# A change to a kernel

A Trainium2 kernel in raw Bass. Each change is traced through the code before it is run; then its result is given, and at the end why.

## The inputs

From the reference program:

~~~python
D_MODEL = 1024
BATCH = 1
SEQ = 256
DEPTH = 1
DEC_BATCH = 8
DEC_SEQ = 1
PAST_LEN = 2048
PAGE_SIZE = 128
D_MIX = D_MODEL
D_ATTN = D_MIX // 2
D_CONV = D_MIX - D_ATTN
HEAD_DIM = 64
N_HEADS = D_ATTN // HEAD_DIM
CONV_W = 3
MOBA_BLOCK = 256
MOBA_TOPK = 3
D_FF = 2816
FFN_CONV_W = 3
Q_CHUNK = 16
LN_EPS = 1e-5
DEEPNORM_ALPHA = (2.0 * DEPTH) ** 0.25
DEEPNORM_BETA = (8.0 * DEPTH) ** -0.25
D_IN_PROJ = 3 * D_ATTN + 3 * D_CONV
SPLITS = (D_ATTN, 2 * D_ATTN, 3 * D_ATTN, 3 * D_ATTN + D_CONV, 3 * D_ATTN + 2 * D_CONV)
kernel_name = "hymba_moba_shortconv_convffn_deepnorm_step"
_drawn_inputs = setup_inputs
def setup_inputs(seed: int = 0) -> dict:
    key = jax.random.key(seed)
    ks = jax.random.split(key, 20)
    n_pages = PAST_LEN // PAGE_SIZE
    n_phys = (DEC_BATCH * n_pages * 5) // 4
    f32 = jnp.float32
    x_prompt = jax.random.normal(ks[0], (BATCH, SEQ, D_MODEL), f32)
    x_sample = jax.random.normal(ks[1], (DEC_BATCH, DEC_SEQ, D_MODEL), f32)
    cache_k = jax.random.normal(ks[2], (DEPTH, n_phys, PAGE_SIZE, N_HEADS, HEAD_DIM), f32)
    cache_v = jax.random.normal(ks[3], (DEPTH, n_phys, PAGE_SIZE, N_HEADS, HEAD_DIM), f32) * DEEPNORM_BETA
    state_conv = jax.random.normal(ks[4], (DEPTH, DEC_BATCH, CONV_W - 1, D_CONV), f32)
    state_ffn_conv = jax.random.normal(ks[5], (DEPTH, DEC_BATCH, FFN_CONV_W - 1, 2 * D_FF), f32) * DEEPNORM_BETA
    page_table = jax.random.permutation(ks[6], n_phys)[:DEC_BATCH * n_pages].reshape(DEC_BATCH, n_pages).astype(jnp.int32)
    col_scale = jnp.concatenate([jnp.ones((2 * D_ATTN,), f32), jnp.full((D_ATTN,), DEEPNORM_BETA, f32),
                                 jnp.ones((3 * D_CONV,), f32)])
    w_in = jax.random.normal(ks[7], (DEPTH, D_MODEL, D_IN_PROJ), f32) * D_MODEL ** -0.5 * col_scale
    w_conv = jax.random.normal(ks[8], (DEPTH, CONV_W, D_CONV), f32) * CONV_W ** -0.5
    w_out = jax.random.normal(ks[9], (DEPTH, D_MIX, D_MODEL), f32) * D_MIX ** -0.5 * DEEPNORM_BETA
    ln1_g = 1.0 + 0.02 * jax.random.normal(ks[10], (DEPTH, D_MODEL), f32)
    ln1_b = 0.02 * jax.random.normal(ks[11], (DEPTH, D_MODEL), f32)
    w_ffn_up = jax.random.normal(ks[12], (DEPTH, D_MODEL, 2 * D_FF), f32) * D_MODEL ** -0.5 * DEEPNORM_BETA
    w_ffn_conv = jax.random.normal(ks[13], (DEPTH, FFN_CONV_W, 2 * D_FF), f32) * FFN_CONV_W ** -0.5
    w_ffn_down = jax.random.normal(ks[14], (DEPTH, D_FF, D_MODEL), f32) * D_FF ** -0.5 * DEEPNORM_BETA
    ln2_g = 1.0 + 0.02 * jax.random.normal(ks[15], (DEPTH, D_MODEL), f32)
    ln2_b = 0.02 * jax.random.normal(ks[16], (DEPTH, D_MODEL), f32)
    return {"x_prompt": x_prompt, "x_sample": x_sample, "cache_k": cache_k, "cache_v": cache_v,
            "state_conv": state_conv, "state_ffn_conv": state_ffn_conv, "page_table": page_table,
            "w_in": w_in, "w_conv": w_conv, "w_out": w_out, "ln1_g": ln1_g, "ln1_b": ln1_b,
            "w_ffn_up": w_ffn_up, "w_ffn_conv": w_ffn_conv, "w_ffn_down": w_ffn_down,
            "ln2_g": ln2_g, "ln2_b": ln2_b}
def setup_inputs(seed=0):
    import zlib
    import numpy as np
    out = dict(_drawn_inputs(seed))
    spreads = {}
    factors = {'ln1_g': 7.962, 'ln1_b': 7.743, 'ln2_g': 8.131, 'ln2_b': 8.153}
    for name, (base, spread) in spreads.items():
        noise = np.random.default_rng([zlib.crc32(name.encode()), seed]).standard_normal(out[name].shape)
        drawn = base * np.exp(spread * noise) if base else spread * noise
        out[name] = __import__('jax').numpy.asarray(drawn.astype(out[name].dtype))
    for name, factor in factors.items():
        out[name] = (out[name] * factor).astype(out[name].dtype)
    return out
~~~

## The kernel

This version passes the check below. Parts that the changes do not touch are left out, as marked.

~~~python
from contextlib import ExitStack
import numpy as np
import concourse.bass as bass
from concourse import mybir
ALU = mybir.AluOpType
ACT = mybir.ActivationFunctionType
AX = mybir.AxisListType
F32 = mybir.dt.float32
F32R = mybir.dt.float32r
I32 = mybir.dt.int32
P = 128
D = 1024
KT = D // P
NPR = 256
NS = 8
R = NPR + NS
NH, DH = 8, 64
DA = NH * DH
NPAGE, PAGE = 16, 128
NBLK = 8
TOPK = 3
PAST = NPAGE * PAGE
FF = 2816
FT = FF // P
ALPHA = 2.0 ** 0.25
EPS = 1e-5
ZW = 2 + NPR + 3 * NS
UW = ZW - 2
TAIL = NPR - 2
NTAIL = R - TAIL
GP = 4
SLOTS = NPAGE // GP
GD = GP - 1
FAR = 1.0e30
BIG = -1.0e30
STATE_ROWS = 2 * NS
STACK = STATE_ROWS + 3
def build(nc, x_prompt, x_sample, cache_k, cache_v, state_conv, state_ffn_conv, page_table,
# ... lines 39 to 50 left out
    with ctx:
        def sb(name, shape, dt=F32):
            return ctx.enter_context(nc.sbuf_tensor(name, shape, dt))[:]
        def sem(name):
            return ctx.enter_context(nc.semaphore(name))
# ... lines 56 to 64 left out
        rows = sb("rows", [P, 2, D])
        srows = sb("srows", [P, D])
        stT = sb("stT", [P, 48, STACK])
        lnr = sb("lnr", [16, P])
        lnT = sb("lnT", [P, 16])
        xsP = sb("xsP", [P, KT, 32])
        attention_mem = nc.sbuf_base - KT * 32 * 4
        T = sb("T", [P, NS, NPAGE + 1, NH])
# ... lines 73 to 76 left out
        OM = sb("OM", [P, 2, DA])
# ... lines 78 to 89 left out
        KV = sb("KV", [P, SLOTS * GP * DA])
# ... lines 91 to 118 left out
        w2 = [KV[:, s * FT * P:(s + 1) * FT * P] for s in range(2)]
        Z = KV[:, 2 * FT * P:2 * FT * P + 4 * ZW].rearrange("p (s n) -> p s n", s=4)
        U = KV[:, 2 * FT * P + 4 * ZW:2 * FT * P + 8 * ZW].rearrange("p (s n) -> p s n", s=4)
        uprows = sb("uprows", [2 * FT, NTAIL, P])
        def at(name, offset, shape):
            return nc.alloc_sbuf_tensor_at(name, shape, F32R, offset=offset)[:]
        unit = FT * P * 4
        whi = [at("whi0", wring_mem, [P, FT * P]), at("whi1", attention_mem, [P, FT * P])]
        wlo = [at("wlo0", wring_mem + unit, [P, FT * P]), at("wlo1", attention_mem + unit, [P, FT * P])]
        x1h = at("x1h", attention_mem + 2 * unit, [P, KT, R])
        assert attention_mem + 2 * unit + KT * R * 4 <= attention_end
        x1l = at("x1l", qk_mem + FT * R * 4, [P, KT, R])
        fh = at("fh", zbuf_mem, [P, FT, R])
        fl = at("fl", qk_mem, [P, FT, R])
        ftmp = sb("ftmp", [P, 2, R])
        rT = xT
        x1T = catT
# ... lines 136 to 139 left out
        ps = ctx.enter_context(nc.psum_tensor("ps", [P, 8, 512], F32))[:]
# ... lines 141 to 163 left out
        s_kused, s_vused = sem("k_slot_used"), sem("v_slot_used")
# ... lines 165 to 190 left out
        s_b1, s_x1 = sem("x1_ps"), sem("x1_ready")
        s_wu = [sem(f"w_up_landed{i}") for i in range(2)]
        s_hi, s_lo = sem("weights_high"), sem("weights_low")
        s_x1h, s_x1l = sem("x1_high"), sem("x1_low")
        s_fh, s_fs = sem("f_high"), sem("f_split")
        s_u, s_uz = sem("up_product"), sem("up_copied")
        s_zs = sem("up_states")
        s_c1 = sem("conv_steps")
        s_cv = sem("up_convolved")
        s_si = sem("silu_ready")
        s_f = sem("f_ready")
        s_utps, s_ut = sem("up_tail_ps"), sem("up_tail_rows")
        s_wd = [sem(f"w_down_landed{i}") for i in range(2)]
        s_dn, s_r2 = sem("down_product"), sem("residual2")
# ... lines 205 to 208 left out
        def states(t, n):
            return t[:, n, 0:STATE_ROWS].rearrange("p (b k) -> p b k", k=2)
        def tap(t, n, k):
            return t[:, n, STATE_ROWS + k:STATE_ROWS + k + 1]
        def new_cols(z):
            return z[:, NPR + 4:ZW:3]
        block = ctx.enter_context(nc.Block())
        @block.sync
        def _(sp):
# ... lines 218 to 222 left out
            def page_ids(b, first=0, n=NPAGE):
                return nc.values_load_multi_w_load_instructions(
                    pt[0:1, bass.ds(b * NPAGE + first, n)], engines=[mybir.EngineType.SP],
                    min_val=0, max_val=n_phys - 1)[1]
            def load(pages, ids, dst, landed):
                for g in range(GP):
                    sp.dma_start(dst[:, g, :], pages[bass.ds(ids[g], 1)].rearrange("o t d -> (o t) d")).then_inc(landed, 16)
# ... lines 230 to 248 left out
            with sp.Fori(1, NS) as b:
                ids = page_ids(b)
                for s in range(SLOTS):
                    sp.wait_ge(s_kused, b * SLOTS + (s + 1 - SLOTS))
                    load(pages_k, ids[GP * s:], kv[:, s], s_kv[s])
            ids = page_ids(0)
# ... lines 255 to 258 left out
            for s in range(SLOTS):
                sp.wait_ge(s_kused, (NS - 1) * SLOTS + s + 1)
                load(pages_v, ids[GP * s:], kv[:, s], s_kv[s])
            with sp.Fori(1, NS // 2) as i:
                for odd in range(2):
                    ids = page_ids(2 * i + odd)
                    for s in range(SLOTS):
                        sp.wait_ge(s_vused, 8 * i + (4 * odd + s + 1 - 8))
                        load(pages_v, ids[GP * s:], values_in[odd][:, s], (s_ve, s_kv)[odd][s])
            sp.wait_ge(s_rowcp, 6)
            kvr = rows.rearrange("p r (w d) -> p r w d", w=2)
            for w, (dst, dsts) in enumerate(((k_prompt, k_sample), (v_prompt, v_sample))):
                sp.dma_start(dst[0, 0].rearrange("(r p) h d -> p r (h d)", p=P), kvr[:, :, w, :]).then_inc(s_kvo, 16)
                sp.dma_start(dsts[0].rearrange("b t h d -> (b t) (h d)"),
                             srows[0:NS, w * DA:(w + 1) * DA]).then_inc(s_kvo, 16)
            sp.wait_ge(s_vused, NS * SLOTS)
            sp.dma_start(g2, ln2_g[0].partition_broadcast(P)).then_inc(s_g2, 16)
            sp.dma_start(b2, ln2_b[0].partition_broadcast(P)).then_inc(s_g2, 16)
# ... lines 277 to 279 left out
            def load_up(u, s):
                half = w2[s][:, 0:KT * 2 * P].rearrange("p (k a n) -> p k a n", k=KT, a=2)
                for a in range(2):
                    sp.dma_start(half[:, :, a, :], wup[:, :, bass.ds(u * P + a * FF, P)]).then_inc(s_wu[s], 16)
            sp.wait_ge(s_vused, NS * SLOTS)
            for s in range(2):
                load_up(s, s)
            with sp.Fori(1, FT // 2) as j:
                for s in range(2):
                    sp.wait_ge(s_lo, 2 * j + (s - 1))
                    load_up(2 * j + s, s)
            for s in range(2):
                sp.wait_ge(s_lo, FT - 1 + s)
                sp.dma_start(w2[s].rearrange("p (k n) -> p k n", k=FT), wdown[:, :, s * P:(s + 1) * P]).then_inc(s_wd[s], 16)
            with sp.Fori(1, KT // 2) as j:
                for s in range(2):
                    sp.wait_ge(s_lo, 2 * j + (FT + s - 1))
                    sp.dma_start(w2[s].rearrange("p (k n) -> p k n", k=FT),
                                 wdown[:, :, bass.ds(j * 2 * P + s * P, P)]).then_inc(s_wd[s], 16)
            sp.wait_ge(s_ut, 3)
            sp.dma_start(ffn_conv_prompt[0, 0].rearrange("r (n f) -> n r f", f=P), uprows[:, 0:2, :]).then_inc(s_out, 16)
            sp.dma_start(ffn_conv_sample[0, :, 1, :].rearrange("b (n f) -> n b f", f=P), uprows[:, 2:NTAIL, :]).then_inc(s_out, 16)
            yp = y_prompt[0].rearrange("(r p) d -> p r d", p=P)
            for r in range(2):
                sp.wait_ge(s_y, r + 1)
                sp.dma_start(yp[:, r, :], rows[:, r, :]).then_inc(s_out, 16)
            sp.wait_ge(s_y, 3)
            sp.dma_start(y_sample.rearrange("b t d -> (b t) d"), srows[0:NS, :]).then_inc(s_out, 16)
            sp.wait_ge(s_kvo, 16 * 4)
            sp.wait_ge(s_out, 16 * 9)
        @block.gpsimd
        def _(pool):
            steps = 0
            def chain(ins):
                nonlocal steps
                steps += 1
                ins.then_inc(s_pool, 1)
                pool.wait_ge(s_pool, steps)
            nc.gpsimd.memset(xsP, 0.0).then_inc(s_pad, 1)
            nc.gpsimd.memset(ones, 1.0).then_inc(s_ones, 1)
            nc.gpsimd.memset(nhalf, -0.5).then_inc(s_zero, 1)
            nc.gpsimd.memset(Pw, 0.0).then_inc(s_zero, 1)
            nc.gpsimd.memset(cz[:, 0:2], 0.0).then_inc(s_zero, 1)
            pool.wait_ge(s_zero, 3)
            pool.wait_ge(s_std, 2)
            for t in range(4):
                pool.wait_ge(s_ze, 20 + t + 1)
                nc.gpsimd.tensor_tensor(zT[:, 20 + t, :], zT[:, 16 + t, :], zT[:, 20 + t, :], ALU.mult).then_inc(s_ch, 1)
            pool.wait_ge(s_ch, 4)
            for t in range(4):
                chain(nc.gpsimd.tensor_copy(cz[:, 2:2 + NPR], zT[:, 20 + t, 0:NPR]))
# ... lines 331 to 338 left out
                nc.gpsimd.tensor_tensor(catT[:, 4 + t, NPR:R], cu[:, NPR + 2:UW:3], zT[:, 12 + t, NPR:R],
                                        ALU.mult).then_inc(s_cvT, 1)
            pool.wait_ge(s_rowcp, 6)
            kvr = rows.rearrange("p r (w d) -> p r w d", w=2)
            with pool.Fori(0, 4) as t:
                nc.gpsimd.tensor_copy(stage[:, 0, :], zT[:, bass.ds(t, 1), 0:NPR].rearrange("p o n -> p (o n)")).then_inc(s_stg, 1)
                nc.gpsimd.tensor_copy(stage[:, 1, :], zT[:, bass.ds(t + 4, 1), 0:NPR].rearrange("p o n -> p (o n)")).then_inc(s_stg, 1)
                nc.gpsimd.tensor_copy(vstage, kvr[:, :, 1, bass.ds(t * P, P)]).then_inc(s_stg, 1)
                pool.wait_ge(s_ho, 2 * t + 2)
            pool.wait_ge(s_vused, NS * SLOTS)
            nc.gpsimd.memset(Z[:, :, 0:2], 0.0).then_inc(s_zs, 1)
            def deviations(first):
                for r in range(3):
                    n = P if r < 2 else NS
                    pool.wait_ge(s_var, first + r + 1)
                    chain(nc.gpsimd.tensor_scalar(mv[0:n, r, 1:2], mv[0:n, r, 1:2], EPS, None, ALU.add))
                    nc.gpsimd.tensor_tensor(rstd[0:n, r:r + 1], mv[0:n, r, 1:2], nhalf[0:n, :], ALU.pow).then_inc(s_rstd, 1)
            deviations(0)
            with pool.Fori(0, FT // 2) as j:
                for q in range(4):
                    pool.wait_ge(s_cv, 4 * j + (q + 1))
                    src = stT[:, bass.ds(2 * j + (q // 2 + q % 2 * FT), 1), 0:STATE_ROWS].rearrange("p o (b k) -> p (o b) k", k=2)
                    dst = Z[:, q, 2 + NPR:ZW].rearrange("p (b k) -> p b k", k=3)[:, :, 0:2]
                    nc.gpsimd.tensor_copy(dst, src).then_inc(s_zs, 1)
                    if q % 2:
                        s = q // 2
                        pool.wait_ge(s_f, 2 * j + (s + 1))
                        ht = fh[:, bass.ds(2 * j + s, 1), :].rearrange("p o n -> p (o n)")
                        nc.gpsimd.tensor_copy(ht, ftmp[:, s, :]).then_inc(s_fh, 1)
                        pool.wait_ge(s_fh, 2 * j + (s + 1))
                        nc.gpsimd.tensor_tensor(fl[:, bass.ds(2 * j + s, 1), :].rearrange("p o n -> p (o n)"),
                                                ftmp[:, s, :], ht, ALU.subtract).then_inc(s_fs, 1)
            deviations(3)
        @block.scalar
        def _(act):
            def load_win(c):
                act.dma_start(wring[:, c % 2, :].rearrange("p (k n) -> p k n", k=KT),
                              win[:, :, c * 512:(c + 1) * 512]).then_inc(s_win[c % 2], 16)
            load_win(0)
            for b in range(NS):
                if b == 2:
                    load_win(1)
                act.wait_ge(s_qbps, b + 1)
                nc.scalar.activation(qb[:, b, :], ps[:, 4 + b % 2, :], ACT.Copy).then_inc(s_qb, 1)
            def sum_products(b, s):
                act.wait_ge(s_kused, SLOTS * b + (s + 1))
                for g in range(GD, GP):
                    for h in range(NH):
                        x = prod[:, s % 2, g * DA + h * DH:g * DA + (h + 1) * DH]
                        dst = T[:, bass.ds(b, 1), GP * s + g, h:h + 1].rearrange("p o h -> p (o h)")
                        ins = nc.scalar.activation(x, x, ACT.Copy, accum_out=dst)
                ins.then_inc(s_reda, 1)
            sum_products(0, 0)
            sum_products(0, 1)
            act.wait_ge(s_stps, 1)
            nc.scalar.activation(stT[:, 0:24, :].rearrange("p n r -> p (n r)"), ps[:, 0, 0:24 * STACK], ACT.Copy).then_inc(s_std, 1)
            act.wait_ge(s_stps, 2)
            nc.scalar.activation(stT[:, 24:48, :].rearrange("p n r -> p (n r)"), ps[:, 1, 0:24 * STACK], ACT.Copy).then_inc(s_std, 1)
            for k in range(KT):
                act.wait_ge(s_xps, k + 1)
                nc.scalar.activation(xT[:, k, :], ps[:, (2 + k) % 4, 0:R], ACT.Copy).then_inc(s_xc, 1)
            def z_tile(n):
                act.wait_ge(s_z, n + 1)
                nc.scalar.activation(zT[:, n, :], ps[:, n % 4, 0:R], ACT.Copy).then_inc(s_ze, 1)
# ... lines 403 to 418 left out
            for n in range(6):
# ... lines 420 to 422 left out
                else:
                    nc.scalar.activation(srows[0:NS, (n - 4) * DA:(n - 3) * DA], ps[0:NS, n % 4, :], ACT.Copy).then_inc(s_rowcp, 1)
            def exponentials(x):
                act.wait_ge(s_sh, x + 1)
                nc.scalar.activation(T[:, 4 * x:4 * x + 4], T[:, 4 * x:4 * x + 4], ACT.Exp, scale=0.125).then_inc(s_ex, 1)
            exponentials(0)
            for i in range(SLOTS):
# ... lines 430 to 439 left out
                    for r, (a, b) in enumerate(((0, P), (P, 3 * P))):
                        nc.scalar.activation(hs[:, s, a:b], hs[:, s, a:b], ACT.Exp, bias=hst[:, s, 1, r:r + 1], scale=0.125,
                                             accum_out=hst[:, s, 2, r:r + 1]).then_inc(s_he, 1)
                for s in range(2):
                    act.wait_ge(s_htp, 2 * i + s + 1)
                    nc.scalar.activation(hT[:, s, :], ps[:, 1 + s, 0:3 * P], ACT.Copy).then_inc(s_ht, 1)
                act.wait_ge(s_ho, 2 * i + 2)
                nc.scalar.activation(catT[:, bass.ds(i, 1), 0:NPR].rearrange("p o n -> p (o n)"),
                                     ps[:, 3, 0:NPR], ACT.Copy).then_inc(s_hoc, 1)
                act.wait_ge(s_ot, i + 2)
                nc.scalar.activation(catT[:, 0:4, bass.ds(2 * i + NPR, 2)],
                                     ps[:, 0, 0:8].rearrange("p (t s) -> p t s", s=2), ACT.Copy).then_inc(s_otc, 1)
            for m in range(KT):
                act.wait_ge(s_b1, m + 1)
                nc.scalar.activation(x1T[:, m, :], ps[:, m % 4, 0:R], ACT.Identity, bias=lnT[:, 8 + m:9 + m],
                                     scale=lnT[:, m:m + 1]).then_inc(s_x1, 1)
            act.sem_inc(s_uz, 4)
            def up_high(u, s):
                act.wait_ge(s_wu[s], 16 * (u - s) + 32)
                nc.scalar.activation(whi[s][:, 0:KT * 2 * P], w2[s][:, 0:KT * 2 * P], ACT.Copy).then_inc(s_hi, 1)
            def down_high(m, s):
                act.wait_ge(s_wd[s], 8 * (m - s) + 16)
                nc.scalar.activation(whi[s], w2[s], ACT.Copy).then_inc(s_hi, 1)
            def up_unit(u, s):
                for a in range(2):
                    q = 2 * s + a
                    act.wait_ge(s_cv, 2 * u + (a + 1))
                    act.wait_ge(s_u, 2 * u + (a + 1))
                    bank = ps[:, q, :]
                    nc.scalar.activation(Z[:, q, 2:2 + NPR], bank[:, 0:NPR], ACT.Copy)
                    nc.scalar.activation(new_cols(Z[:, q, :]), bank[:, NPR:R], ACT.Copy)
                    nc.scalar.activation(uptail[:, :, bass.ds(u + a * FT, 1)].rearrange("p n o -> p (n o)"),
                                         bank[:, TAIL:R], ACT.Copy).then_inc(s_uz, 1)
                act.wait_ge(s_cv, 2 * u + (2 + 4))
                nc.scalar.activation(U[:, 2 * s, 0:UW], U[:, 2 * s, 0:UW], ACT.Silu).then_inc(s_si, 1)
            up_high(0, 0)
            up_high(1, 1)
            with act.Fori(0, FT // 2 - 1) as j:
                for s in range(2):
                    act.wait_ge(s_u, 4 * j + (2 * s + 2))
                    up_high(2 * j + (s + 2), s)
                    up_unit(2 * j + s, s)
            for s in range(2):
                act.wait_ge(s_u, 2 * (FT - 2 + s) + 2)
                down_high(s, s)
                up_unit(FT - 2 + s, s)
            for c in range(3):
                act.wait_ge(s_utps, c + 1)
                n = min(4, NTAIL - 4 * c)
                nc.scalar.activation(uprows[:, 4 * c:4 * c + n, :].rearrange("p r f -> p (r f)"),
                                     ps[0:2 * FT, 4 + c, 0:n * P], ACT.Copy).then_inc(s_ut, 1)
            with act.Fori(1, KT // 2) as j:
                for s in range(2):
                    act.wait_ge(s_dn, 2 * j + (s - 1))
                    down_high(2 * j + s, s)
        @block.vector
        def _(dve):
            steps = 0
            def chain(ins):
                nonlocal steps
                steps += 1
                ins.then_inc(s_dve, 1)
                dve.wait_ge(s_dve, steps)
# ... lines 503 to 507 left out
            q4 = qb.rearrange("p b (o d) -> p b o d", o=1)
            def token_scores(first, end):
                with dve.Fori(first, end) as b:
                    dve.wait_ge(s_qb, b + 1)
                    q = q4[:, bass.ds(b, 1)].rearrange("p b o d -> p (b o) d").to_broadcast([P, GP, DA])
                    for s0 in (0, 2):
                        for s in (s0, s0 + 1):
                            dve.wait_ge(s_kv[s], 16 * GP * b + 16 * GP)
                            dve.wait_ge(s_red, SLOTS * b + (s + 1))
                            dve.wait_ge(s_reda, SLOTS * b + (s + 1))
                            nc.vector.tensor_tensor(prod[:, s % 2, :].rearrange("p (g d) -> p g d", g=GP), kv[:, s], q,
                                                    ALU.mult).then_inc(s_kused, 1)
                        for s in (s0, s0 + 1):
                            dve.wait_ge(s_kused, SLOTS * b + (s + 1))
                            dst = T[:, bass.ds(b, 1), GP * s:GP * s + GD, :].rearrange("p o g h -> p (o g h)")
                            nc.vector.tensor_reduce(dst, prod[:, s % 2, 0:GD * DA].rearrange("p (m d) -> p m d", d=DH),
                                                    AX.X, ALU.add)\
                                .then_inc(s_red, 1)
            def softmax(x):
# ... lines 527 to 555 left out
                chain(nc.vector.tensor_reduce(m32, ps[0:32, 5, 0:P], AX.X, ALU.max))
                nc.vector.tensor_scalar(dg32, ident[0:32, 0:32], m32[:, 0:1], None, ALU.mult).then_inc(s_dg, 1)
                dve.wait_ge(s_mps, x + 1)
                mb = ps[:, 5, P:P + 32].rearrange("p (b o h) -> p b o h", b=4, o=1).to_broadcast([P, 4, NPAGE + 1, NH])
                nc.vector.tensor_tensor(Th, Th, mb, ALU.subtract).then_inc(s_sh, 1)
                dve.wait_ge(s_ex, x + 1)
                ow = Th[:, :, NPAGE, :]
# ... lines 563 to 573 left out
            dve.wait_ge(s_lnps, 1)
            nc.vector.tensor_copy(lnT, ps[:, 6, 0:16]).then_inc(s_lnT, 1)
            dve.wait_ge(s_ze, 8)
            chain(nc.vector.tensor_tensor(qkT, zT[:, 0:4, NPR:R], zT[:, 4:8, NPR:R], ALU.mult))
# ... lines 578 to 580 left out
            token_scores(3, NS - 1)
            dve.wait_ge(s_red, 2 + (NS - 1) * SLOTS)
            dve.wait_ge(s_reda, 2 + (NS - 1) * SLOTS)
            softmax(0)
            token_scores(NS - 1, NS)
            dve.wait_ge(s_reda, 2 + NS * SLOTS)
            rd = rden.rearrange("p x (b o h) -> p (x b) o h", b=4, o=1)
            dve.wait_ge(s_zero, 3)
            dve.sem_inc(s_om, 2)
            def sample_weights(i):
                for s in range(2):
                    nc.vector.tensor_tensor(Pw[:, s, :, 0:NH], T[:, bass.ds(2 * i + s, 1)].rearrange("p o g h -> p (o g) h"),
                                            rd[:, bass.ds(2 * i + s, 1)].rearrange("p b o h -> p (b o) h")
                                            .to_broadcast([P, NPAGE + 1, NH]), ALU.mult).then_inc(s_pw, 1)
            def masked_values(i, s):
                dve.wait_ge(s_vused, 8 * i + (4 * s + 4))
                nc.vector.tensor_tensor(OM[:, s, :], ps[:, 6 + s, :], diag, ALU.mult).then_inc(s_om, 1)
            def head_probabilities(i):
# ... lines 599 to 607 left out
                for s in range(2):
                    dve.wait_ge(s_hm, 2 * i + (s + 1))
                    nc.vector.tensor_scalar(hst[:, s, 1, :], hst[:, s, 0, :], -0.125, None, ALU.mult).then_inc(s_nm, 1)
                for s in range(2):
                    dve.wait_ge(s_he, 4 * i + (2 * s + 2))
# ... lines 613 to 623 left out
            with dve.Fori(1, 4) as i:
# ... lines 625 to 627 left out
                dve.wait_ge(s_htp, 2 * i)
                head_probabilities(i)
                masked_values(i, 1)
            def normalise(n, x, out, r, first):
                for c in range(2):
                    last = nc.vector.bn_stats(stats[0:n, r, c, :], x[:, c * 512:(c + 1) * 512])
                chain(last)
                nc.vector.bn_aggr(mv[0:n, r, :], stats[0:n, r, :, :]).then_inc(s_var, 1)
                dve.wait_ge(s_rstd, first + r + 1)
                return nc.vector.tensor_scalar(out, x, mv[0:n, r, 0:1], rstd[0:n, r:r + 1], ALU.subtract, ALU.mult)
            row_tiles = ((P, ps[:, 4:6, :], rows[:, 0, :]), (P, ps[:, 6:8, :], rows[:, 1, :]),
                         (NS, ps[0:NS, 2:4, :], srows[0:NS, :]))
            for m in range(KT):
                dve.wait_ge(s_mix, m + 1)
                nc.vector.scalar_tensor_tensor(rT[:, m, :], xT[:, m, :], ALPHA, ps[:, m % 4, 0:R], ALU.mult, ALU.add)\
                    .then_inc(s_r1, 1)
            dve.wait_ge(s_kvo, 64)
            for r, (n, x, out) in enumerate(row_tiles):
                dve.wait_ge(s_n1, r + 1)
                normalise(n, x.rearrange("p c n -> p (c n)"), out, r, 0).then_inc(s_xh1, 1)
            for m in range(KT):
                dve.wait_ge(s_x1, m + 1)
                nc.vector.tensor_copy(x1h[:, m, :], x1T[:, m, :]).then_inc(s_x1h, 1)
                dve.wait_ge(s_x1h, m + 1)
                nc.vector.tensor_tensor(x1l[:, m, :], x1T[:, m, :], x1h[:, m, :], ALU.subtract).then_inc(s_x1l, 1)
            def low(v, s, n):
                dve.wait_ge(s_hi, v + 1)
                nc.vector.tensor_tensor(wlo[s][:, 0:n], w2[s][:, 0:n], whi[s][:, 0:n], ALU.subtract).then_inc(s_lo, 1)
            dve.sem_inc(s_cv, 4)
            def up_unit(u, s):
                for a in range(2):
                    dve.wait_ge(s_zs, 2 * u + (a + 2))
                    dve.wait_ge(s_uz, 2 * u + (a + 1 + 4))
                for k in (2, 1, 0):
                    for a in range(2):
                        q = 2 * s + a
                        w = stT[:, bass.ds(u + a * FT, 1), STATE_ROWS + k:STATE_ROWS + k + 1].rearrange("p o k -> p (o k)")
                        if k == 2:
                            ins = nc.vector.tensor_scalar(U[:, q, 0:UW], Z[:, q, 2:ZW], w, None, ALU.mult)
                        else:
                            dve.wait_ge(s_c1, 4 * u + (2 * (1 - k) + a + 1))
                            ins = nc.vector.scalar_tensor_tensor(U[:, q, 0:UW], Z[:, q, k:k + UW], w, U[:, q, 0:UW],
                                                                 ALU.mult, ALU.add)
                        ins.then_inc(s_c1 if k else s_cv, 1)
                dve.wait_ge(s_si, u + 1)
                dve.wait_ge(s_fs, u + 1)
                nc.vector.tensor_tensor(ftmp[:, s, 0:NPR], U[:, 2 * s, 0:NPR], U[:, 2 * s + 1, 0:NPR], ALU.mult)
                nc.vector.tensor_tensor(ftmp[:, s, NPR:R], U[:, 2 * s, NPR + 2:UW:3], U[:, 2 * s + 1, NPR + 2:UW:3],
                                        ALU.mult).then_inc(s_f, 1)
            dve.sem_inc(s_fs, 2)
            for s in range(2):
                low(s, s, KT * 2 * P)
            with dve.Fori(0, FT // 2 - 1) as j:
                for s in range(2):
                    low(2 * j + (s + 2), s, KT * 2 * P)
                    up_unit(2 * j + s, s)
            for s in range(2):
                low(FT + s, s, FT * P)
                up_unit(FT - 2 + s, s)
            dve.sem_inc(s_r2, 2)
            def second_residual(m, s):
                dve.wait_ge(s_dn, m + 1)
                nc.vector.scalar_tensor_tensor(rT[:, bass.ds(m, 1), :].rearrange("p o n -> p (o n)"),
                                               x1T[:, bass.ds(m, 1), :].rearrange("p o n -> p (o n)"),
                                               ALPHA, ps[:, s, 0:R], ALU.mult, ALU.add).then_inc(s_r2, 1)
            with dve.Fori(0, KT // 2 - 1) as j:
                for s in range(2):
                    low(2 * j + (FT + s + 2), s, FT * P)
                    second_residual(2 * j + s, s)
            for s in range(2):
                second_residual(KT - 2 + s, s)
# ... lines 699 to 705 left out
        def _(pe):
            def product(out, lhs, rhs, first=True, last=True):
                n = len(lhs)
                for k in range(n):
                    ins = nc.tensor.matmul(out, lhs[k], rhs[k], start=first and k == 0, stop=last and k == n - 1)
                return ins
            def turn(out, in_, n=P):
                return nc.tensor.transpose(out, in_, ident[0:n, 0:n])
            pe.wait_ge(s_id, 16)
# ... lines 715 to 727 left out
            for b in range(NS):
                if b >= 2:
                    pe.wait_ge(s_qb, b - 1)
                nc.tensor.matmul(ps[:, 4 + b % 2, :], sel[:, b:b + 1].to_broadcast([P, P]), qs,
                                 start=True, stop=True).then_inc(s_qbps, 1)
            pe.wait_ge(s_stack, 64)
            for n in range(48):
# ... lines 735 to 738 left out
            for k in range(KT):
# ... lines 740 to 743 left out
                for r in range(2):
                    turn(ps[:, (2 + k) % 4, r * P:(r + 1) * P], rows[:, r, k * P:(k + 1) * P])
                turn(ps[:, (2 + k) % 4, NPR:R], srows[0:NS, k * P:(k + 1) * P], NS).then_inc(s_xps, 1)
            pe.wait_ge(s_xc, KT)
            x_tiles = [xT[:, k, :] for k in range(KT)]
            def chunk(c):
                w = wring[:, c % 2, :].rearrange("p (k n) -> p k n", k=KT)
                pe.wait_ge(s_win[c % 2], 16 * (c // 2 + 1))
                for i in range(4):
                    n = 4 * c + i
                    if n >= 4:
                        pe.wait_ge(s_ze, n - 3)
                    product(ps[:, n % 4, 0:R], [w[:, k, i * P:(i + 1) * P] for k in range(KT)], x_tiles).then_inc(s_z, 1)
# ... lines 757 to 759 left out
            pe.wait_ge(s_xsP, 1)
            turn(ps[:, 6, 0:16], lnr, 16).then_inc(s_lnps, 1)
            for c in range(2, 5):
                chunk(c)
# ... lines 764 to 779 left out
            def gate_sums(x):
                pe.wait_ge(s_ownT, 4)
                pe.wait_ge(s_red, 16 * (x + 1) + 2)
                pe.wait_ge(s_reda, 16 * (x + 1) + 2)
                nc.tensor.matmul(ps[:, 4, :], ones, T[:, 4 * x:4 * x + 4, 0:NPAGE, :].rearrange("p b g h -> p b (g h)"),
                                 start=True, stop=True).then_inc(s_gps, 1)
            def softmax_sums(x):
                pe.wait_ge(s_pm, x + 1)
                turn(ps[0:32, 5, 0:P], smax).then_inc(s_pmps, 1)
                pe.wait_ge(s_dg, x + 1)
                nc.tensor.matmul(ps[:, 5, P:P + 32], ones[0:32, :], dg32, start=True, stop=True).then_inc(s_mps, 1)
                pe.wait_ge(s_sm, x + 1)
                nc.tensor.matmul(ps[:, 5, 160:192], ones, msum, start=True, stop=True).then_inc(s_dps, 1)
            gate_sums(0)
            softmax_sums(0)
# ... lines 795 to 803 left out
            def values(i, s):
                pe.wait_ge(s_pw, 2 * i + (s + 1))
                pe.wait_ge(s_om, 2 * i + (s + 1))
                for sl in range(SLOTS):
# ... lines 808 to 814 left out
                    if sl == SLOTS - 1:
                        ins = nc.tensor.matmul(ps[0:32, 6 + s, :], Pw[0:NS, s, NPAGE, :], srows[0:NS, DA:2 * DA],
                                               start=False, stop=True)
                    ins.then_inc(s_vused, 1)
            def head_scores(i):
                pe.wait_ge(s_stg, 3 * i + 3)
                for s in range(2):
                    h = slice(64 * s, 64 * s + 64)
                    nc.tensor.matmul(ps[:, 4 + s, 0:P], stage[h, 0, 0:P], stage[h, 1, 0:P], start=True, stop=True)
                    nc.tensor.matmul(ps[:, 4 + s, P:3 * P], stage[h, 0, P:NPR], stage[h, 1, :], start=True, stop=True)\
                        .then_inc(s_sc, 1)
            def outputs(i):
# ... lines 827 to 831 left out
                for s in range(2):
# ... lines 833 to 835 left out
                    nc.tensor.matmul(out, v[0], hT[:, s, 0:NPR], start=True, stop=False)
                    nc.tensor.matmul(out[:, P:NPR], v[1], hT[:, s, NPR:3 * P], start=False, stop=True).then_inc(s_ho, 1)
                pe.wait_ge(s_otc, i + 1)
                for s in range(2):
# ... lines 840 to 865 left out
            def to_rows(done):
                for bank, c0, n in ((4, 0, P), (6, P, P), (2, NPR, NS)):
                    for m in range(KT):
                        ins = turn(ps[0:n, bank + m // 4, m % 4 * P:(m % 4 + 1) * P], rT[:, m, c0:c0 + n])
                    ins.then_inc(done, 1)
            pe.wait_ge(s_r1, KT)
            to_rows(s_n1)
            for r in range(3):
                pe.wait_ge(s_xh1, r + 1)
            for m in range(KT):
                if m >= 4:
                    pe.wait_ge(s_x1, m - 3)
                for r in range(2):
                    turn(ps[:, m % 4, r * P:(r + 1) * P], rows[:, r, m * P:(m + 1) * P])
                turn(ps[:, m % 4, NPR:R], srows[0:NS, m * P:(m + 1) * P], NS).then_inc(s_b1, 1)
            def split_product(out, wh, wl, xh, xl):
                n = len(wh)
                for k in range(n):
                    nc.tensor.matmul(out, wh[k], xh[k], start=k == 0, stop=False)
                    nc.tensor.matmul(out, wh[k], xl[k], start=False, stop=False)
                    ins = nc.tensor.matmul(out, wl[k], xh[k], start=False, stop=k == n - 1)
                return ins
            pe.wait_ge(s_x1l, KT)
            with pe.Fori(0, FT // 2) as j:
                for s in range(2):
                    wh, wl = (w[s][:, 0:KT * 2 * P].rearrange("p (k a n) -> p k a n", k=KT, a=2) for w in (whi, wlo))
                    pe.wait_ge(s_lo, 2 * j + (s + 1))
                    for a in range(2):
                        pe.wait_ge(s_uz, 4 * j + (2 * s + a + 1))
                        split_product(ps[:, 2 * s + a, 0:R], [wh[:, k, a, :] for k in range(KT)],
                                      [wl[:, k, a, :] for k in range(KT)], [x1h[:, k, :] for k in range(KT)],
                                      [x1l[:, k, :] for k in range(KT)]).then_inc(s_u, 1)
            pe.wait_ge(s_uz, 4 + 2 * FT)
            for r in range(NTAIL):
                ins = turn(ps[0:2 * FT, 4 + r // 4, r % 4 * P:(r % 4 + 1) * P], uptail[:, r, :])
                if r % 4 == 3 or r == NTAIL - 1:
                    ins.then_inc(s_utps, 1)
            pe.wait_ge(s_fs, FT + 2)
            with pe.Fori(0, KT // 2) as j:
                for s in range(2):
                    wh, wl = (w[s].rearrange("p (k n) -> p k n", k=FT) for w in (whi, wlo))
                    pe.wait_ge(s_lo, 2 * j + (FT + s + 1))
                    pe.wait_ge(s_r2, 2 * j + (s + 1))
                    split_product(ps[:, s, 0:R], [wh[:, k, :] for k in range(FT)], [wl[:, k, :] for k in range(FT)],
                                  [fh[:, k, :] for k in range(FT)], [fl[:, k, :] for k in range(FT)]).then_inc(s_dn, 1)
            pe.wait_ge(s_r2, 2 + KT)
            pe.wait_ge(s_ut, 3)
            to_rows(s_n2)
def constants():
    h = np.arange(1, NH + 1, dtype=np.float64)
    sl = (-8.0 * 2.0 ** (-8.0 * h / NH)).astype(np.float32)
    tok = np.arange(P)
    past = PAST - (np.arange(NPAGE)[None, :] * PAGE + tok[:, None])
    k = np.arange(P)
    d00 = tok[:, None] - k[None, :]
    own = np.where(d00 >= 0, d00, FAR)
    diag = np.zeros((P, NH, DH), np.float32)
# ... lines 923 to 938 left out
_INS = ["x_prompt", "x_sample", "cache_k", "cache_v", "state_conv", "state_ffn_conv", "page_table",
        "w_in", "w_conv", "w_out", "ln1_g", "ln1_b", "w_ffn_up", "w_ffn_conv", "w_ffn_down", "ln2_g", "ln2_b"]
_OUTS = [(1, NPR, D), (NS, 1, D), (1, 1, NPR, NH, DH), (1, 1, NPR, NH, DH), (1, 1, 2, DA), (1, 1, 2, 2 * FF),
         (1, NS, 1, NH, DH), (1, NS, 1, NH, DH), (1, NS, 2, DA), (1, NS, 2, 2 * FF)]
def kernel(**inputs):
# ... lines 944 to 949 left out
    for name, a in given.items():
        arrays[f"in_{name}"] = a
        args.append(nc.dram_tensor(f"in_{name}", a.shape, mybir.dt.from_np(a.dtype), kind="ExternalInput").ap())
    for i, shape in enumerate(_OUTS):
        args.append(nc.dram_tensor(f"out_{i}", shape, F32, kind="ExternalOutput").ap())
# ... lines 955 to 958 left out
~~~

## The check

Each version is built for the chip and then run in the instruction-level simulator with its race detector on. The run must end, and the outputs must be finite and agree with the reference within bounds. A version can fail by a data race, a semaphore race, a deadlock, NaN or inf, wrong values, a read of memory that it has not written, or a refusal by the build. The simulator fills memory that was never written with NaN and refuses most reads of bytes that still belong to an earlier tile.

## Change 1, to the kernel above

~~~diff
--- before.py
+++ after.py
@@ -354,20 +354,27 @@
                     chain(nc.gpsimd.tensor_scalar(mv[0:n, r, 1:2], mv[0:n, r, 1:2], EPS, None, ALU.add))
                     nc.gpsimd.tensor_tensor(rstd[0:n, r:r + 1], mv[0:n, r, 1:2], nhalf[0:n, :], ALU.pow).then_inc(s_rstd, 1)
             deviations(0)
-            with pool.Fori(0, FT // 2) as j:
-                for q in range(4):
-                    pool.wait_ge(s_cv, 4 * j + (q + 1))
-                    src = stT[:, bass.ds(2 * j + (q // 2 + q % 2 * FT), 1), 0:STATE_ROWS].rearrange("p o (b k) -> p (o b) k", k=2)
-                    dst = Z[:, q, 2 + NPR:ZW].rearrange("p (b k) -> p b k", k=3)[:, :, 0:2]
+            def unit_states(u, s):
+                for a in range(2):
+                    pool.wait_ge(s_cv, 2 * u + (a + 1))
+                    src = stT[:, bass.ds(u + a * FT, 1), 0:STATE_ROWS].rearrange("p o (b k) -> p (o b) k", k=2)
+                    dst = Z[:, 2 * s + a, 2 + NPR:ZW].rearrange("p (b k) -> p b k", k=3)[:, :, 0:2]
                     nc.gpsimd.tensor_copy(dst, src).then_inc(s_zs, 1)
-                    if q % 2:
-                        s = q // 2
-                        pool.wait_ge(s_f, 2 * j + (s + 1))
-                        ht = fh[:, bass.ds(2 * j + s, 1), :].rearrange("p o n -> p (o n)")
-                        nc.gpsimd.tensor_copy(ht, ftmp[:, s, :]).then_inc(s_fh, 1)
-                        pool.wait_ge(s_fh, 2 * j + (s + 1))
-                        nc.gpsimd.tensor_tensor(fl[:, bass.ds(2 * j + s, 1), :].rearrange("p o n -> p (o n)"),
-                                                ftmp[:, s, :], ht, ALU.subtract).then_inc(s_fs, 1)
+            def split_f(u, s):
+                pool.wait_ge(s_f, u + 1)
+                ht = fh[:, bass.ds(u, 1), :].rearrange("p o n -> p (o n)")
+                nc.gpsimd.tensor_copy(ht, ftmp[:, s, :]).then_inc(s_fh, 1)
+                pool.wait_ge(s_fh, u + 1)
+                nc.gpsimd.tensor_tensor(fl[:, bass.ds(u, 1), :].rearrange("p o n -> p (o n)"),
+                                        ftmp[:, s, :], ht, ALU.subtract).then_inc(s_fs, 1)
+            for s in range(2):
+                unit_states(s, s)
+            with pool.Fori(0, FT // 2 - 1) as j:
+                for s in range(2):
+                    split_f(2 * j + s, s)
+                    unit_states(2 * j + (s + 2), s)
+            for s in range(2):
+                split_f(FT - 2 + s, s)
             deviations(3)
         @block.scalar
         def _(act):
@@ -449,17 +456,20 @@
                 act.wait_ge(s_ot, i + 2)
                 nc.scalar.activation(catT[:, 0:4, bass.ds(2 * i + NPR, 2)],
                                      ps[:, 0, 0:8].rearrange("p (t s) -> p t s", s=2), ACT.Copy).then_inc(s_otc, 1)
-            for m in range(KT):
-                act.wait_ge(s_b1, m + 1)
-                nc.scalar.activation(x1T[:, m, :], ps[:, m % 4, 0:R], ACT.Identity, bias=lnT[:, 8 + m:9 + m],
-                                     scale=lnT[:, m:m + 1]).then_inc(s_x1, 1)
-            act.sem_inc(s_uz, 4)
             def up_high(u, s):
                 act.wait_ge(s_wu[s], 16 * (u - s) + 32)
                 nc.scalar.activation(whi[s][:, 0:KT * 2 * P], w2[s][:, 0:KT * 2 * P], ACT.Copy).then_inc(s_hi, 1)
             def down_high(m, s):
                 act.wait_ge(s_wd[s], 8 * (m - s) + 16)
                 nc.scalar.activation(whi[s], w2[s], ACT.Copy).then_inc(s_hi, 1)
+            act.wait_ge(s_vused, NS * SLOTS)
+            up_high(0, 0)
+            up_high(1, 1)
+            for m in range(KT):
+                act.wait_ge(s_b1, m + 1)
+                nc.scalar.activation(x1T[:, m, :], ps[:, 4 + m % 4, 0:R], ACT.Identity, bias=lnT[:, 8 + m:9 + m],
+                                     scale=lnT[:, m:m + 1]).then_inc(s_x1, 1)
+            act.sem_inc(s_uz, 4)
             def up_unit(u, s):
                 for a in range(2):
                     q = 2 * s + a
@@ -470,19 +480,24 @@
                     nc.scalar.activation(new_cols(Z[:, q, :]), bank[:, NPR:R], ACT.Copy)
                     nc.scalar.activation(uptail[:, :, bass.ds(u + a * FT, 1)].rearrange("p n o -> p (n o)"),
                                          bank[:, TAIL:R], ACT.Copy).then_inc(s_uz, 1)
+            def silu(u, s):
                 act.wait_ge(s_cv, 2 * u + (2 + 4))
                 nc.scalar.activation(U[:, 2 * s, 0:UW], U[:, 2 * s, 0:UW], ACT.Silu).then_inc(s_si, 1)
-            up_high(0, 0)
-            up_high(1, 1)
-            with act.Fori(0, FT // 2 - 1) as j:
-                for s in range(2):
-                    act.wait_ge(s_u, 4 * j + (2 * s + 2))
-                    up_high(2 * j + (s + 2), s)
-                    up_unit(2 * j + s, s)
-            for s in range(2):
-                act.wait_ge(s_u, 2 * (FT - 2 + s) + 2)
-                down_high(s, s)
-                up_unit(FT - 2 + s, s)
+            def period(u, s, high, *unit):
+                act.wait_ge(s_u, 2 * u + 2)
+                high(*unit, s)
+                silu(u - 1, 1 - s)
+                up_unit(u, s)
+            act.wait_ge(s_u, 2)
+            up_high(2, 0)
+            up_unit(0, 0)
+            with act.Fori(0, FT // 2 - 2) as j:
+                period(2 * j + 1, 1, up_high, 2 * j + 3)
+                period(2 * j + 2, 0, up_high, 2 * j + 4)
+            period(FT - 3, 1, up_high, FT - 1)
+            period(FT - 2, 0, down_high, 0)
+            period(FT - 1, 1, down_high, 1)
+            silu(FT - 1, 1)
             for c in range(3):
                 act.wait_ge(s_utps, c + 1)
                 n = min(4, NTAIL - 4 * c)
@@ -637,7 +652,12 @@
                 return nc.vector.tensor_scalar(out, x, mv[0:n, r, 0:1], rstd[0:n, r:r + 1], ALU.subtract, ALU.mult)
             row_tiles = ((P, ps[:, 4:6, :], rows[:, 0, :]), (P, ps[:, 6:8, :], rows[:, 1, :]),
                          (NS, ps[0:NS, 2:4, :], srows[0:NS, :]))
+            def low(v, s, n):
+                dve.wait_ge(s_hi, v + 1)
+                nc.vector.tensor_tensor(wlo[s][:, 0:n], w2[s][:, 0:n], whi[s][:, 0:n], ALU.subtract).then_inc(s_lo, 1)
             for m in range(KT):
+                if m >= 4 and m < 6:
+                    low(m - 4, m - 4, KT * 2 * P)
                 dve.wait_ge(s_mix, m + 1)
                 nc.vector.scalar_tensor_tensor(rT[:, m, :], xT[:, m, :], ALPHA, ps[:, m % 4, 0:R], ALU.mult, ALU.add)\
                     .then_inc(s_r1, 1)
@@ -650,9 +670,6 @@
                 nc.vector.tensor_copy(x1h[:, m, :], x1T[:, m, :]).then_inc(s_x1h, 1)
                 dve.wait_ge(s_x1h, m + 1)
                 nc.vector.tensor_tensor(x1l[:, m, :], x1T[:, m, :], x1h[:, m, :], ALU.subtract).then_inc(s_x1l, 1)
-            def low(v, s, n):
-                dve.wait_ge(s_hi, v + 1)
-                nc.vector.tensor_tensor(wlo[s][:, 0:n], w2[s][:, 0:n], whi[s][:, 0:n], ALU.subtract).then_inc(s_lo, 1)
             dve.sem_inc(s_cv, 4)
             def up_unit(u, s):
                 for a in range(2):
@@ -669,21 +686,28 @@
                             ins = nc.vector.scalar_tensor_tensor(U[:, q, 0:UW], Z[:, q, k:k + UW], w, U[:, q, 0:UW],
                                                                  ALU.mult, ALU.add)
                         ins.then_inc(s_c1 if k else s_cv, 1)
+            def gated(u, s):
                 dve.wait_ge(s_si, u + 1)
                 dve.wait_ge(s_fs, u + 1)
                 nc.vector.tensor_tensor(ftmp[:, s, 0:NPR], U[:, 2 * s, 0:NPR], U[:, 2 * s + 1, 0:NPR], ALU.mult)
                 nc.vector.tensor_tensor(ftmp[:, s, NPR:R], U[:, 2 * s, NPR + 2:UW:3], U[:, 2 * s + 1, NPR + 2:UW:3],
                                         ALU.mult).then_inc(s_f, 1)
             dve.sem_inc(s_fs, 2)
-            for s in range(2):
-                low(s, s, KT * 2 * P)
-            with dve.Fori(0, FT // 2 - 1) as j:
-                for s in range(2):
-                    low(2 * j + (s + 2), s, KT * 2 * P)
-                    up_unit(2 * j + s, s)
-            for s in range(2):
-                low(FT + s, s, FT * P)
-                up_unit(FT - 2 + s, s)
+            def period(u, s, v, n):
+                low(v, s, n)
+                gated(u - 1, 1 - s)
+                up_unit(u, s)
+            low(2, 0, KT * 2 * P)
+            up_unit(0, 0)
+            with dve.Fori(0, FT // 2 - 2) as j:
+                period(2 * j + 1, 1, 2 * j + 3, KT * 2 * P)
+                period(2 * j + 2, 0, 2 * j + 4, KT * 2 * P)
+            period(FT - 3, 1, FT - 1, KT * 2 * P)
+            period(FT - 2, 0, FT, FT * P)
+            gated(FT - 2, 0)
+            up_unit(FT - 1, 1)
+            gated(FT - 1, 1)
+            low(FT + 1, 1, FT * P)
             dve.sem_inc(s_r2, 2)
             def second_residual(m, s):
                 dve.wait_ge(s_dn, m + 1)
@@ -876,38 +900,47 @@
                 if m >= 4:
                     pe.wait_ge(s_x1, m - 3)
                 for r in range(2):
-                    turn(ps[:, m % 4, r * P:(r + 1) * P], rows[:, r, m * P:(m + 1) * P])
-                turn(ps[:, m % 4, NPR:R], srows[0:NS, m * P:(m + 1) * P], NS).then_inc(s_b1, 1)
-            def split_product(out, wh, wl, xh, xl):
+                    turn(ps[:, 4 + m % 4, r * P:(r + 1) * P], rows[:, r, m * P:(m + 1) * P])
+                turn(ps[:, 4 + m % 4, NPR:R], srows[0:NS, m * P:(m + 1) * P], NS).then_inc(s_b1, 1)
+            def split_product(out, wh, wl, xh, xl, ready=None, credits=0):
                 n = len(wh)
                 for k in range(n):
+                    if ready is not None:
+                        pe.wait_ge(ready, k + 1 + credits)
                     nc.tensor.matmul(out, wh[k], xh[k], start=k == 0, stop=False)
                     nc.tensor.matmul(out, wh[k], xl[k], start=False, stop=False)
                     ins = nc.tensor.matmul(out, wl[k], xh[k], start=False, stop=k == n - 1)
                 return ins
-            pe.wait_ge(s_x1l, KT)
-            with pe.Fori(0, FT // 2) as j:
-                for s in range(2):
-                    wh, wl = (w[s][:, 0:KT * 2 * P].rearrange("p (k a n) -> p k a n", k=KT, a=2) for w in (whi, wlo))
-                    pe.wait_ge(s_lo, 2 * j + (s + 1))
-                    for a in range(2):
-                        pe.wait_ge(s_uz, 4 * j + (2 * s + a + 1))
-                        split_product(ps[:, 2 * s + a, 0:R], [wh[:, k, a, :] for k in range(KT)],
-                                      [wl[:, k, a, :] for k in range(KT)], [x1h[:, k, :] for k in range(KT)],
-                                      [x1l[:, k, :] for k in range(KT)]).then_inc(s_u, 1)
+            def up_tiles(u, s, first=False):
+                wh, wl = (w[s][:, 0:KT * 2 * P].rearrange("p (k a n) -> p k a n", k=KT, a=2) for w in (whi, wlo))
+                pe.wait_ge(s_lo, u + 1)
+                for a in range(2):
+                    pe.wait_ge(s_uz, 2 * u + (a + 1))
+                    split_product(ps[:, 2 * s + a, 0:R], [wh[:, k, a, :] for k in range(KT)],
+                                  [wl[:, k, a, :] for k in range(KT)], [x1h[:, k, :] for k in range(KT)],
+                                  [x1l[:, k, :] for k in range(KT)], s_x1l if first and a == 0 else None).then_inc(s_u, 1)
+            up_tiles(0, 0, first=True)
+            up_tiles(1, 1)
+            with pe.Fori(1, FT // 2) as j:
+                for s in range(2):
+                    up_tiles(2 * j + s, s)
+            def down_tile(m, s, ready=None, credits=0):
+                wh, wl = (w[s].rearrange("p (k n) -> p k n", k=FT) for w in (whi, wlo))
+                pe.wait_ge(s_lo, m + (FT + 1))
+                pe.wait_ge(s_r2, m + 1)
+                split_product(ps[:, s, 0:R], [wh[:, k, :] for k in range(FT)], [wl[:, k, :] for k in range(FT)],
+                              [fh[:, k, :] for k in range(FT)], [fl[:, k, :] for k in range(FT)], ready, credits)\
+                    .then_inc(s_dn, 1)
             pe.wait_ge(s_uz, 4 + 2 * FT)
+            down_tile(0, 0, s_fs, 2)
             for r in range(NTAIL):
                 ins = turn(ps[0:2 * FT, 4 + r // 4, r % 4 * P:(r % 4 + 1) * P], uptail[:, r, :])
                 if r % 4 == 3 or r == NTAIL - 1:
                     ins.then_inc(s_utps, 1)
-            pe.wait_ge(s_fs, FT + 2)
-            with pe.Fori(0, KT // 2) as j:
-                for s in range(2):
-                    wh, wl = (w[s].rearrange("p (k n) -> p k n", k=FT) for w in (whi, wlo))
-                    pe.wait_ge(s_lo, 2 * j + (FT + s + 1))
-                    pe.wait_ge(s_r2, 2 * j + (s + 1))
-                    split_product(ps[:, s, 0:R], [wh[:, k, :] for k in range(FT)], [wl[:, k, :] for k in range(FT)],
-                                  [fh[:, k, :] for k in range(FT)], [fl[:, k, :] for k in range(FT)]).then_inc(s_dn, 1)
+            down_tile(1, 1)
+            with pe.Fori(1, KT // 2) as j:
+                for s in range(2):
+                    down_tile(2 * j + s, s)
             pe.wait_ge(s_r2, 2 + KT)
             pe.wait_ge(s_ut, 3)
             to_rows(s_n2)
~~~

### Trace

1. Hunks in order.
- Pool: the loop becomes `unit_states` (s_cv, s_zs, `Z`) and `split_f` (s_f, s_fh, s_fs, `fh`, `fl`, `ftmp`); states run two units ahead.
- ACT: `up_high(0,0)`, `up_high(1,1)` move before the `x1T` loop, behind `s_vused >= 32`; `x1T` reads banks 4+m%4.
- ACT: `silu` is split off and runs one period late; loop of 9 trips plus tail.
- DVE: `low(0,0)`, `low(1,1)` move into the `rT` loop at m=4,5.
- DVE: old `low` definition removed.
- DVE: `gated` split off, one period late; new tail order.
- PE: x1 transposes to banks 4..7; per-k waits on s_x1l and s_fs; `down_tile(0,0)` precedes the uptail transposes; the waits `s_x1l >= KT` and `s_fs >= FT+2` go.

2. Counts, FT=22. ACT units: 0; j=0..8 gives 1..18, then `period(FT-3)` is 19, 20, 21. `Fori(0, 9)` with 2j+1, 2j+2 ends at 17, 18, so nothing is skipped. Highs: 0,1,2; 3..20; 21; down 0, down 1: s_hi 24. Silu 0..20 in periods, then 21. DVE lows: 0,1,2; 3..20; 21; 22; 23 in order, each waiting `s_hi >= v+1`. DVE `up_unit`: 0..20, 21. DVE `gated`: periods u=1..20 give 0..19, then `gated(20,0)`, `gated(21,1)`. Pool: states 0,1, then 2..21 for j=0..9; splits 0..21. All totals are unchanged.

3. Do the DVE and ACT tails block each other? DVE: period(20) = low(22), gated(19), up_unit(20); then `gated(20,0)` waits `s_si >= 21`. Silu(20) stands in ACT's period(21,1): `s_u >= 44`, `down_high(1,1)`, silu(20), up_unit(21). s_u 44 needs PE `up_tiles(21)`: `s_lo >= 22` (low 21, issued in period 19), `s_uz >= 43, 44`, which is 4 credits plus units 0..19, already there. `down_high(1,1)` waits `s_wd[1] >= 16`; SP issues that load after `s_lo >= FT-1+1 = 22`, and load 0 after 21. Both are met by low(21). Silu(20) waits `s_cv >= 46` = 4 + 2·21, given by DVE up_unit(20). No cycle.

4. A middle period, u=5, s=1. ACT: s_u 12, up_high(7) needs s_wu[1] 16·6+32=128, the fourth load of slot 1, issued at j=3, s=1 after `s_lo >= 6` (low 5, DVE period 3). Silu(4) needs s_cv 14 (DVE up_unit 4). ACT up_unit(5) needs s_cv 11, 12 (unit 3 convolved). DVE period(5): low(7) needs s_hi 8; gated(4) needs s_si 5, s_fs 5 (split 2 done); up_unit(5) needs s_zs 12, 13 and s_uz 15, 16. Pool states(5) waits s_cv 11, 12 after split_f(3), which needs s_f 4 = gated(3), DVE period 4. Every wait points to an earlier position.

5. `U` reuse. DVE up_unit(u) overwrites `U[:, 2s..2s+1]`, last read by gated(u−2) on DVE and rewritten by silu(u−2). gated(u−2) waited s_si u−1, ordering silu. For the same-engine read then write: up_unit(u) waits s_zs 2u+2, from states(u), which on Pool follows `pool.wait_ge(s_f, u-1)` in split_f(u−2). That wait sees gated(u−2)'s last instruction complete. The first multiply of `gated` carries no increment; the Trainium skill, "PSUM — Partial Sum Buffer", states the VectorE queue is strict FIFO, and its stale-data warning elsewhere concerns read-after-write with no semaphore, whereas here a semaphore on the following instruction intervenes. For u=21, `up_unit(21,1)` follows states(21) after split_f(19). Closed.

6. `ftmp[:, s]`: gated(u) waits s_fs u+1 = 2 credits + splits 0..u−2, the last reader of that slot. `Z`: ACT and Pool writes wait s_cv 2u+a+1, unit u−2's k=0 step; they write disjoint columns. The s_zs ladder 1 + 2u + a + 1 matches.

7. Weight buffers in the steady state. `whi[s]` overwrite by high(u+2) follows `s_u >= 2u+2`; `wlo[s]` follows s_hi. low(23) now comes last, waits s_hi 24 behind s_u 44. SP reload of w2[1] waits `s_lo >= 2j+FT+s-1` = 24 at j=1, s=1, which includes low(23). Unchanged and sound.

8. The early `up_high` and `low`: do `whi`, `wlo` overlay live data? `whi0`, `wlo0` lie at `wring_mem`; `whi1`, `wlo1` start at `attention_mem = nc.sbuf_base - KT*32*4`, the start of `xsP`, and span 2·11264 bytes over `T` and following tensors. The writes cover 8192 bytes each. On ACT they follow the attention loop, whose last waits are `s_ho >= 8` and `s_ot`, so PE's attention outputs are complete, and `s_vused >= 32` covers the value matmuls. `T` (8·17·8·4 = 4352 bytes after 1024 of `xsP`) was last read by `sample_weights`, which precedes those matmuls through s_pw. `OM` is read before s_ot. For `wlo`, DVE issues low(0) at m=4, after `s_mix >= 4`. The open point is `wring`: what the mix matmuls behind s_mix use as weights for `w_out`. Before the change `up_high(0,0)` followed the `x1T` loop and so all mix matmuls; now nothing printed orders it after them. The load of `w_out` and the mix product are left out, so where those weights live is not shown. The printed `load_win` fills `wring` only with `win`, whose readers finished before s_ze and s_rowcp, earlier on ACT. On printed lines no conflict.

9. Can low at m=4 stall the mix? It waits s_hi 1, from `up_high(0,0)`, waiting s_wu[0] 32. SP loads after `s_rowcp >= 6`, `s_vused >= 32` and lines 277 to 279, which are left out. The printed waits do not depend on s_r1, so DVE proceeds; PE stalls briefly only.

10. Banks 4..7 for x1 transposes. They were read by `normalise` for rows 0,1; PE waits s_xh1 1..3 first. Reuse at m>=4 waits `s_x1 >= m-3`. `up_tiles(0)` writes banks 0,1 after `s_uz >= 1`, from `act.sem_inc(s_uz, 4)` after the `x1T` loop; ACT's trailing reads are in banks 4..7, apart from 0..3. Banks 2,3 were last read by normalise r=2, covered by s_xh1 3. Per-k `s_x1l >= k+1` implies x1h[k], as x1l waited s_x1h. By k=7 all eight are seen. `x1h` sits at attention_mem + 2·unit, clear of `wlo1`.

11. `down_tile(0,0)`: bank 0 free after `s_uz >= 48`; `s_lo >= 23` is low(22); `s_r2 >= 1` comes from `dve.sem_inc(s_r2, 2)`, reached after low(23), whose s_hi 24 needs no s_dn. Per k, `s_fs >= k+3` means split k is done, `fh[k]` included via s_fh. At k=21 it is 24, the former wait. The uptail transposes into banks 4..6 follow s_uz 48, which is behind every `x1T` read on ACT through the s_uz increments. ACT reaches s_utps after silu(21), needing s_cv 48 only; no cycle with s_dn. `second_residual` and the down loop keep their numbers: m+23 and m+1 equal the old expressions.

12. Semaphore ambiguity. s_fs: DVE's credit of 2 precedes gated(0), so any Pool increment. s_uz and s_cv credits precede their producers as before. s_r2 credit precedes any s_dn. s_lo and s_hi have one producer each.

13. Weighing. No printed line yields a deadlock, race or miscount. The riskiest new access is the early write of `whi0`/`whi1` and `wlo0`/`wlo1` over `wring` and attention memory; for the printed users it is closed by ACT's `s_ho`/`s_ot` waits and `act.wait_ge(s_vused, NS * SLOTS)`. The residual risk is a data race with the unprinted mix weights. The forecast is a pass.

Verdict before the run: it passes the check (chance of passing: 62 in 100).

### Result

The version passed the check.

## Why change 1 passed

A near version failed with a data race:

~~~text
PsumBankConflict: PSUM bank conflict (core 0): PE WRITE(ps) and the earlier Activation READ(ps) both use PSUM bank 0, partitions 0-31, and nothing orders them: the earlier instruction is Activation instruction #357 and engine PE is only synchronized with Activation instructions through #356.
Prior Instruction I-2325 : ACT Activation wait:S[x1_ps]>=5 out=[dt.float32@catT_set+1056:[[2112, 128], [1, 264]]] in=[dt.float32@ps_set:[[4096, 128], [1, 264]], dt.float32@lnT_set+12:[[16, 128], [1, 1]], dt.float32@lnT_set+4:[[16, 128], [1, 1]], 0] func=ActivationFunctionType.Identity  update:S[x1_ready]++1
[cut]
~~~

From that version to this one:

~~~diff
--- before.py
+++ after.py
@@ -468,5 +468,5 @@
             for m in range(KT):
                 act.wait_ge(s_b1, m + 1)
-                nc.scalar.activation(x1T[:, m, :], ps[:, m % 4, 0:R], ACT.Identity, bias=lnT[:, 8 + m:9 + m],
+                nc.scalar.activation(x1T[:, m, :], ps[:, 4 + m % 4, 0:R], ACT.Identity, bias=lnT[:, 8 + m:9 + m],
                                      scale=lnT[:, m:m + 1]).then_inc(s_x1, 1)
             act.sem_inc(s_uz, 4)
@@ -901,6 +901,6 @@
                     pe.wait_ge(s_x1, m - 3)
                 for r in range(2):
-                    turn(ps[:, m % 4, r * P:(r + 1) * P], rows[:, r, m * P:(m + 1) * P])
-                turn(ps[:, m % 4, NPR:R], srows[0:NS, m * P:(m + 1) * P], NS).then_inc(s_b1, 1)
+                    turn(ps[:, 4 + m % 4, r * P:(r + 1) * P], rows[:, r, m * P:(m + 1) * P])
+                turn(ps[:, 4 + m % 4, NPR:R], srows[0:NS, m * P:(m + 1) * P], NS).then_inc(s_b1, 1)
             def split_product(out, wh, wl, xh, xl, ready=None, credits=0):
                 n = len(wh)
~~~

The tightest place is the hand-over of PSUM banks from the `x1T` copies to the first up product. The change drops `pe.wait_ge(s_x1l, KT)` and waits per k, so the first matmul of `up_tiles(0, 0, first=True)` writes bank 0 after only `s_x1l >= 1`, `s_lo >= 1` and `s_uz >= 1`.

The `s_uz` credit comes from `act.sem_inc(s_uz, 4)`, which is attached to no activation. The Trainium skill, "PSUM — Partial Sum Buffer", states that an increment run on the sequencer is no completion signal, and that two engines on one bank and quadrant collide.

The near version kept `ps[:, m % 4, ...]`. Its message names the activation with `wait:S[x1_ps]>=5`, m=4, reading bank 0. PE had seen only `s_x1 >= 4` (m=7 waits m-3), which covers m=0..3, one instruction short: #357 against #356. The message is cut before the PE instruction; in the code, the next PE write to bank 0 after the m=4 transposes is the k=0 matmul of `up_tiles(0, 0, first=True)`. In the original kernel `s_x1l >= KT` protected these lines, since it follows `s_x1 >= 8`.

With `4 + m % 4` on both the transposes and the activation, the reads leave banks 0..3. Banks 4..7 are free after the `s_xh1` waits, and are next written after `pe.wait_ge(s_uz, 4 + 2 * FT)`, whose 44 further increments sit on later activations. The chip was not run.

The trace in hindsight. Step 10 decided it: "ACT's trailing reads are in banks 4..7, apart from 0..3" is the line the near version lacked, though the step did not say that the `sem_inc` credit signals no completion. Steps 8 and 9 rested on left-out lines: where the mix weights lie, and what SP waits on before `load_up`. The result settles both for the simulator: no race from the early `whi`/`wlo` writes and no deadlock at `low` for m=4, 5. Step 5's order of the increment-free first multiply in `gated` also raised no report there; on the chip it is not run.

To carry over. When a whole-phase wait is replaced by per-tile waits, list the PSUM banks the first matmul writes and check that no earlier reader of those banks is covered only by a standalone `sem_inc` credit with neither a wait for the read nor a drain of its engine before it; an increment attached to the reading instruction, to a later compute instruction of its engine or to a drain covers it.
